# A change to a kernel

A Trainium2 kernel in Tile for eight cores. Each change is traced through the code before it is run; then its result is given, and at the end why.

## The reference

~~~python
import math
import jax, jax.numpy as jnp
from jax import lax
import numpy as np
D_MODEL = 1024
BATCH = 1
SEQ = 1024
DEPTH = 1
D_CONV = D_MODEL
CONV_WIDTH = 3
N_HEADS = 16
HEAD_DIM = 64
D_ATTN = N_HEADS * HEAD_DIM
ATTN_PATTERNS = ((128, 1), (512, 4), (2048, 16))
QB = 128
IN_COLS = 4 * D_CONV + 4 * D_ATTN + 2 * D_MODEL
EPS = 1e-6
kernel_name = "hybrid_gated_shortconv_dilated_alibi_attn"
def rms_norm(x, g):
    xf = x.astype(jnp.float32)
    y = xf * lax.rsqrt(jnp.mean(xf * xf, axis=-1, keepdims=True) + EPS)
    return (y * g.astype(jnp.float32)).astype(x.dtype)
def alibi_slopes(n_heads):
    return jnp.exp2(-8.0 * jnp.arange(1, n_heads + 1, dtype=jnp.float32) / n_heads)
def causal_depthwise_conv(u, w):
    return lax.conv_general_dilated(
        u, w.astype(u.dtype)[:, None, :], window_strides=(1,),
        padding=[(CONV_WIDTH - 1, 0)],
        dimension_numbers=("NWC", "WIO", "NWC"),
        feature_group_count=u.shape[-1])
def dilated_window_attention(q, k, v, window, dilation, slopes):
    B, S, H, Dh = q.shape
    d = dilation
    win = window // dilation
    assert win == QB
    L = S // d
    nb = -(-L // QB)
    Lp = nb * QB
    def to_sub(t):
        t = t.reshape(B, L, d, H, Dh)
        return jnp.pad(t, ((0, 0), (0, Lp - L), (0, 0), (0, 0), (0, 0)))
    qs = (to_sub(q) * (Dh ** -0.5)).reshape(B, nb, QB, d, H, Dh)
    def key_blocks(t):
        tp = jnp.pad(to_sub(t), ((0, 0), (QB, 0), (0, 0), (0, 0), (0, 0)))
        prev = tp[:, :Lp].reshape(B, nb, QB, d, H, Dh)
        cur = tp[:, QB:QB + Lp].reshape(B, nb, QB, d, H, Dh)
        return jnp.concatenate([prev, cur], axis=2)
    kb = key_blocks(k)
    vb = key_blocks(v)
    s = jnp.einsum("bnqrhe,bnkrhe->bnrhqk", qs, kb,
                   preferred_element_type=jnp.float32)
    q_loc = jnp.arange(QB)[:, None] + QB
    k_loc = jnp.arange(2 * QB)[None, :]
    delta = q_loc - k_loc
    key_sub = jnp.arange(nb)[:, None] * QB - QB + jnp.arange(2 * QB)[None, :]
    valid = ((delta >= 0) & (delta <= win))[None] & (key_sub >= 0)[:, None, :]
    bias = -slopes[:, None, None] * (d * delta).astype(jnp.float32)[None]
    s = jnp.where(valid[None, :, None, None], s + bias, -jnp.inf)
    m = jnp.max(s, axis=-1, keepdims=True)
    p = jnp.exp(s - m)
    den = jnp.sum(p, axis=-1)
    lse = m[..., 0] + jnp.log(den)
    o = jnp.einsum("bnrhqk,bnkrhe->bnqrhe", p, vb.astype(jnp.float32))
    o = o / jnp.transpose(den, (0, 1, 4, 2, 3))[..., None]
    o = o.reshape(B, Lp, d, H, Dh)[:, :L].reshape(B, S, H, Dh)
    lse = jnp.transpose(lse, (0, 1, 4, 2, 3)).reshape(B, Lp, d, H)[:, :L].reshape(B, S, H)
    return o, lse
def mixture_of_dilations(q, k, v, slopes):
    outs, lses = [], []
    for window, dilation in ATTN_PATTERNS:
        o, lse = dilated_window_attention(q, k, v, window, dilation, slopes)
        outs.append(o)
        lses.append(lse)
    alpha = jax.nn.softmax(jnp.stack(lses, axis=0), axis=0)
    o = jnp.sum(alpha[..., None] * jnp.stack(outs, axis=0), axis=0)
    return o.astype(q.dtype)
def hybrid_mixer(h, w_in, b_merge, conv_w, w_out_conv, w_out_attn, w_o):
    B, S, _ = h.shape
    proj = jnp.einsum("bsd,dc->bsc", h, w_in)
    splits = np.cumsum([D_CONV] * 4 + [D_ATTN] * 4 + [D_MODEL])
    xc, bg, cg, zc, q, k, v, za, g_conv, g_attn = jnp.split(proj, splits, axis=-1)
    c = causal_depthwise_conv(cg * xc, conv_w)
    y_conv = jnp.einsum("bsc,cd->bsd", jax.nn.silu(zc) * bg * c, w_out_conv)
    shp = (B, S, N_HEADS, HEAD_DIM)
    o = mixture_of_dilations(q.reshape(shp), k.reshape(shp), v.reshape(shp),
                             alibi_slopes(N_HEADS)).reshape(B, S, D_ATTN)
    y_attn = jnp.einsum("bsc,cd->bsd", jax.nn.silu(za) * o, w_out_attn)
    g_conv = jax.nn.sigmoid(g_conv + b_merge[:D_MODEL])
    g_attn = jax.nn.sigmoid(g_attn + b_merge[D_MODEL:])
    merged = g_conv * y_conv + g_attn * y_attn
    return jnp.einsum("bsd,de->bse", merged, w_o)
def setup_float32(seed: int = 0) -> dict:
    key = jax.random.key(0)
    ks = jax.random.split(key, 10)
    f32 = jnp.float32
    x = jax.random.normal(ks[0], (BATCH, SEQ, D_MODEL), f32)
    norm_g = 1.0 + 0.02 * jax.random.normal(ks[1], (DEPTH, D_MODEL), f32)
    w_in = jax.random.normal(ks[2], (DEPTH, D_MODEL, IN_COLS), f32) * D_MODEL ** -0.5
    b_merge = 0.01 * jax.random.normal(ks[3], (DEPTH, 2 * D_MODEL), f32)
    conv_w = jax.random.normal(ks[4], (DEPTH, CONV_WIDTH, D_CONV), f32) * CONV_WIDTH ** -0.5
    w_out_conv = jax.random.normal(ks[5], (DEPTH, D_CONV, D_MODEL), f32) * D_CONV ** -0.5
    w_out_attn = jax.random.normal(ks[6], (DEPTH, D_ATTN, D_MODEL), f32) * D_ATTN ** -0.5
    w_o = jax.random.normal(ks[7], (DEPTH, D_MODEL, D_MODEL), f32) * D_MODEL ** -0.5
    final_g = 1.0 + 0.02 * jax.random.normal(ks[8], (D_MODEL,), f32)
    return {"x": x, "norm_g": norm_g, "w_in": w_in, "b_merge": b_merge,
            "conv_w": conv_w, "w_out_conv": w_out_conv, "w_out_attn": w_out_attn,
            "w_o": w_o, "final_g": final_g}
def reference_float32(x, norm_g, w_in, b_merge, conv_w, w_out_conv, w_out_attn, w_o, final_g):
    h = x
    for layer in range(DEPTH):
        u = rms_norm(h, norm_g[layer])
        h = h + hybrid_mixer(u, w_in[layer], b_merge[layer], conv_w[layer],
                             w_out_conv[layer], w_out_attn[layer], w_o[layer])
    return rms_norm(h, final_g)
_drawn_inputs = setup_float32
def setup_float32(seed=0):
    import zlib
    import numpy as np
    out = dict(_drawn_inputs(seed))
    spreads = {}
    factors = {'norm_g': 3.994, 'b_merge': 29.547, 'final_g': 8.952}
    for name, (base, spread) in spreads.items():
        noise = np.random.default_rng([zlib.crc32(name.encode()), seed]).standard_normal(out[name].shape)
        drawn = base * np.exp(spread * noise) if base else spread * noise
        out[name] = __import__('jax').numpy.asarray(drawn.astype(out[name].dtype))
    for name, factor in factors.items():
        out[name] = (out[name] * factor).astype(out[name].dtype)
    return out
def setup_inputs():
    return {k: jnp.asarray(v).astype(jnp.bfloat16) for k, v in setup_float32(0).items()}
def reference(**inputs):
    out = reference_float32(**{k: v.astype(jnp.float32) for k, v in inputs.items()})
    return jax.tree.map(lambda v: v.astype(jnp.bfloat16), out)
~~~

## The kernel

This version passes the check below.

~~~python
import numpy as np
import concourse.bass as bass
from concourse import mybir
from concourse.masks import make_identity
from concourse.libnrt import PhysicalAddress
from concourse.replica_groups import get_dma_mask_from_physical
AF = mybir.ActivationFunctionType
ALU = mybir.AluOpType
BF = mybir.dt.bfloat16
F32 = mybir.dt.float32
F32R = mybir.dt.float32r
G8 = [list(range(8))]
EPS = 1e-6
NEG = -1.0e30
AGROUPS = (((0, 4), (4, 8)), ((0, 8),))
BGROUPS = (((1, 4), (4, 8)), ((1, 4), (4, 8)))
PIECES = tuple((k, k + 1) for k in range(8))
PSEM = (0, 1, 2, 3, 4, 5, 6, 12)
ALL = ("core_a", "core_b", "hbm")
ORDER = (3, 2, 1, 0, 7, 6, 5, 4)
ARRIVE = {6: 13.7, 7: 16.7, 2: 18.1, 0: 19.6, 3: 21.2, 1: 22.7, 8: 24.2, 9: 25.7}
LAT = 0.13
DBG = 0
XA = 656
RSAT = 2
UPOOL = (7,)
STEPS = (((0, 2), (2, 4), (4, 6), (6, 8)), ((0, 2), (2, 4), (4, 5), (5, 6), (6, 8)))
QKAT = 13.7
TWO = ("mm", "lg0", "lg1", "p0", "p1", "pts0", "pts1", "th3")
class Op:
    pass
class Sched:
    def __init__(self, slots):
        self.ops, self.free = [], {r: [0.0] * n for r, n in slots.items()}
        self.now = None
    def op(self, eng, dur, fn, deps=(), at=0.0, prio=0.0, acq=(), rel=()):
        o = Op()
        o.eng, o.dur, o.fn, o.at, o.prio, o.acq, o.rel = eng, dur, fn, at, prio, acq, list(rel)
        o.deps = [d for d in deps if d is not None]
        o.n, o.end = len(self.ops), None
        self.ops.append(o)
        return o
    def hold(self, slot, o):
        self.free[slot][0] = None
        o.slot = {slot: 0}
        o.taker = {slot: o}
        o.rel.append(slot)
    def link(self):
        taken = set()
        for o in self.ops:
            o.slot = getattr(o, "slot", {})
            o.taker = getattr(o, "taker", {})
            for r in o.rel:
                seen, wave = set(), [o]
                while r not in o.taker:
                    wave = [d for w in wave for d in w.deps if d not in seen]
                    seen.update(wave)
                    for d in wave:
                        if r in d.acq and (r, d.n) not in taken:
                            taken.add((r, d.n))
                            o.taker[r] = d
                            break
    def next(self, r):
        return min(((t, i) for i, t in enumerate(self.free[r]) if t is not None), default=None)
    def buf(self, r):
        return f"{r}_{self.now.slot[r]}"
    def emit(self, clock):
        self.link()
        todo = list(self.ops)
        while todo:
            best = None
            for eng, now in clock.items():
                ready = []
                for o in todo:
                    if o.eng != eng or any(d.end is None for d in o.deps) or any(self.next(r) is None for r in o.acq):
                        continue
                    t = max([o.at] + [d.end + (LAT if d.eng != eng else 0.0) for d in o.deps])
                    t = max([t] + [self.next(r)[0] + LAT for r in o.acq])
                    ready.append((t, o))
                if not ready:
                    continue
                first = min(t for t, _ in ready)
                start = max(first, now if eng != "NET" else 0.0)
                _, _, t, o = min((o.prio, o.n, t, o) for t, o in ready if t <= start + 1e-9)
                start = max(t, start)
                if best is None or (start, o.n) < best[:2]:
                    best = (start, o.n, o)
            start, _, o = best
            for r in o.acq:
                o.slot[r] = self.next(r)[1]
                self.free[r][o.slot[r]] = None
            o.end = start + o.dur
            if o.eng != "NET":
                clock[o.eng] = o.end
            for r in o.rel:
                self.free[r][o.taker[r].slot[r]] = o.end
            todo.remove(o)
            if DBG: print("%8.3f %7.3f %s %s" % (start, o.dur, o.eng, o.prio))
            self.now = o
            if o.fn is not None:
                o.fn()
        return clock
def input_shard_spec():
    return {"conv_w": (None, None, ALL), "x": (None, ALL, None)}
def _tables():
    q = np.arange(128)[:, None]
    j = np.arange(1024)[None, :]
    delta = q + 896 - j
    c = np.zeros(delta.shape, np.int64)
    for window, d in ((128, 1), (512, 4), (2048, 16)):
        c += (delta >= 0) & (delta % d == 0) & (delta <= window)
    logc = np.where(c > 0, np.log(np.maximum(c, 1).astype(np.float64)), NEG).astype(np.float32)
    slopes = np.exp2(-8.0 * np.arange(1, 17) / 16).astype(np.float32)
    sl = np.zeros((128, 16), np.float32)
    sl[:, :] = -slopes[None, :]
    pair = (np.arange(128)[:, None] % 32 == np.arange(128)[None, :] % 32).astype(np.float32)
    return logc, sl, pair
def kernel(tc, ins, outs):
    nc = tc.nc
    logc_np, sl_np, pair_np = _tables()
    logc_d = nc.inline_tensor(logc_np)
    sl_d = nc.inline_tensor(sl_np)
    pair_d = nc.inline_tensor(pair_np)
    x, w_in = ins["x"][0], ins["w_in"][0]
    out = outs[0][0]
    with (
        tc.sbuf_pool(name="const", bufs=1) as cp,
        tc.sbuf_pool(name="work", bufs=2) as wp2,
        tc.sbuf_pool(name="slots", bufs=1) as wp,
        tc.psum_pool(name="ps", bufs=1) as ps,
    ):
        ub = cp.tile([128, 8192], BF, name="ub")
        uh = [
            ub[:, a * 1024 : b * 1024].rearrange("p (r k s) -> p r k s", r=8, k=b - a) for a, b in PIECES
        ]
        rsrow = cp.tile([1, 8, 128], F32R, name="rsrow")
        rb = [cp.tile([128, 8, 64], BF, name=f"rb{i}") for i in range(2)]
        ra = [cp.tile([128, 8, 64], BF, name=f"ra{i}") for i in range(2)]
        rg = [[cp.tile([128, 8, 64], BF, name=f"rg{i}{t}") for t in range(2)] for i in range(2)]
        od = nc.dram_tensor("o_all", [2, 2, 8, 32, 1024], BF)[:, :, :, :, :]
        xd = nc.dram_tensor("x_all", [1024, 1024], BF)[:, :]
        with tc.collective(
            replica_groups=G8,
            shared_outs=[*uh] + [t[:] for t in (rsrow, *rb, *ra, *rg[0], *rg[1])] + [xd, od],
            sems=13,
        ) as cc:
            with tc.manual_schedule():
                _body(tc, nc, cc, cp, wp, wp2, ps, ins, x, w_in, out, pair_d, sl_d, logc_d, ub, uh, rsrow, rb, ra, rg, xd, od)
def _body(tc, nc, cc, cp, wp, wp2, ps, ins, x, w_in, out, pair_d, sl_d, logc_d, ub, uh, rsrow, rb, ra, rg, xd, od):
    xo = cp.tile([128, 1024], BF, name="xo")
    nc.sync.dma_start(out=xo[:, 0:XA], in_=x[:, 0:XA])
    grow = cp.tile([8, 128], BF, name="grow")
    nc.scalar.dma_start(out=grow[:], in_=ins["norm_g"][0].rearrange("(k p) -> k p", k=8))
    nc.scalar.dma_start(out=xo[:, XA:1024], in_=x[:, XA:1024])
    warm = cp.tile([128, 512], BF, name="warm")
    nc.vector.memset(warm[:], 0.0)
    mhalf = cp.tile([128, 1], F32, name="mhalf")
    nc.vector.memset(mhalf[:], -0.5)
    epst = cp.tile([128, 1], F32, name="epst")
    nc.vector.memset(epst[:], EPS)
    tiny = cp.tile([128, 1], F32, name="tiny")
    nc.scalar.activation(tiny[:], mhalf[:], AF.Sqrt, scale=-1.0)
    idn = cp.tile([128, 128], BF, name="idn")
    make_identity(nc, idn[:])
    idn_r = cp.tile([128, 128], F32R, name="idn_r")
    nc.gpsimd.tensor_copy(idn_r[:], idn[:])
    ones = cp.tile([1, 128], F32, name="ones")
    nc.vector.memset(ones[:], 1.0)
    ones_r = cp.tile([1, 128], F32R, name="ones_r")
    nc.vector.tensor_copy(ones_r[:], ones[:])
    pid = nc.sync.partition_id()
    wvz = cp.tile([128, 8, 256], BF, name="wvz")
    wst = {g: cp.tile([128, 8, 128], BF, name=f"w{g}")[:] for g in (0, 1, 2, 3, 4, 5, 8, 9)}
    wst[6] = wvz[:, :, 0:128]
    wst[7] = wvz[:, :, 128:256]
    def load_w(g, k0=0, k1=8):
        return nc.sync.dma_start(
            out=wst[g][:, k0:k1, :],
            in_=w_in[k0 * 128 : k1 * 128, bass.ds(pid * 128 + g * 1024, 128)].rearrange("(k p) c -> p k c", p=128),
        )
    load_w(4, 0, 3)
    load_w(5, 0, 3)
    xr = cp.tile([128, 1024], BF, name="xr")
    nc.gpsimd.memset(xr[0:64, :], 0.0)
    xq = [cp.tile([128, 256], BF, name=f"xq{c}") for c in range(2)]
    pair = cp.tile([128, 128], F32, name="pair")
    wps = ps.tile([128, 512], F32, name="mm_0")
    def warm_up(*widths):
        for w in widths:
            nc.tensor.matmul(wps[:, 0:w], warm[:, 0:128], warm[:, 0:w], start=True, stop=True)
    ss = cp.tile([128, 2], F32, name="ss")
    rt = cp.tile([128, 1], F32, name="rt")
    rs = cp.tile([128, 1], F32R, name="rs")
    rs_row = cp.tile([1, 128], F32R, name="rs_row")
    junk = wp.tile([128, 1024], BF, name="junk", tag="p0_0")
    warm_up(512, 512, 512, 512)
    gps = ps.tile([128, 8], BF, name="o")
    nc.tensor.transpose(gps[:], grow[:], idn[0:8, 0:8])
    gf = cp.tile([128, 8], F32, name="gf")
    nc.vector.tensor_copy(gf[:], gps[:])
    nc.scalar.activation(junk[:, 0:XA], xo[:, 0:XA], AF.Square, scale=1.0 / 32, accum_out=ss[:, 0:1])
    tps = [
        ps.tile([128, k1 - k0, 128], BF, name=t) for (k0, k1), t in zip(PIECES[:5], ("pt", "s0", "s1", "o", "mm_1"))
    ]
    uss = [cp.tile([128, k1 - k0, 128], BF, name=f"us{j}") for j, (k0, k1) in enumerate(PIECES)]
    def turn(j, *widths):
        for k in range(*PIECES[j]):
            nc.tensor.transpose(tps[j][:, k - PIECES[j][0], :], xo[:, k * 128 : (k + 1) * 128], idn[:])
        warm_up(*widths)
    def evict(j, act):
        for k in range(*PIECES[j]):
            o, i, g = uss[j][:, k - PIECES[j][0], :], tps[j][:, k - PIECES[j][0], :], gf[:, k : k + 1]
            if act:
                nc.scalar.activation(o, i, AF.Copy, scale=g)
            else:
                nc.vector.tensor_scalar(o, i, g, None, ALU.mult)
    unmet = {}
    def sent(sem, inc, dst, last=True):
        total, dsts = unmet.pop(sem, (0, []))
        total, dsts = total + inc, [*dsts, dst]
        if last:
            cc.wait_inc(cc.sems[sem], total, acquire=dsts)
        else:
            unmet[sem] = total, dsts
    def send(j):
        inc = cc.remote_dma_broadcast_einops(
            uh[j], uss[j][:], remote_sem=cc.sems[PSEM[j]], repeat="R p k s -> S p R k s"
        )
        sent(PSEM[j], inc, uh[j])
    def more_w(k0, k1):
        for g in (4, 5):
            nc.gpsimd.memset(wst[g][:, k0 : k0 + 1, 0:2], 0.0)
            load_w(g, k0, k1)
    turn(0, 256)
    evict(0, False)
    send(0)
    turn(1, 256)
    evict(1, False)
    send(1)
    more_w(3, 6)
    nc.vector.tensor_tensor_reduce(
        junk[:, XA:1024], xo[:, XA:1024], xo[:, XA:1024], 1.0 / 1024, EPS, ALU.mult, ALU.add, ss[:, 1:2]
    )
    turn(2, 256)
    turn(3, 256)
    turn(4, 256)
    evict(3, True)
    evict(2, False)
    send(2)
    nc.scalar.activation(rt[:], ss[:, 0:1], AF.Sqrt, bias=ss[:, 1:2])
    with nc.allow_low_precision(reason="the rows' scales are rounded once, to 12 bits"):
        nc.vector.reciprocal(rs[:], rt[:])
    rest = ps.tile([128, 3, 128], BF, name="pt")
    tps.extend(rest[:, j : j + 1, :] for j in range(3))
    turn(5)
    turn(6)
    turn(7, 256)
    evict(5, True)
    evict(4, False)
    evict(6, True)
    evict(7, True)
    rp = ps.tile([1, 128], F32, name="o")
    nc.tensor.matmul(rp[:], rs[:], idn_r[:], start=True, stop=True)
    nc.vector.tensor_copy(rs_row[:], rp[:])
    inc = cc.remote_dma_broadcast_einops(rsrow[:], rs_row[:], remote_sem=cc.sems[7], repeat="R p f -> S p R f")
    cc.wait_inc(cc.sems[7], inc, acquire=[rsrow[:]])
    send(3)
    send(4)
    more_w(6, 8)
    send(5)
    send(6)
    send(7)
    nc.gpsimd.memset(wvz[:, 0:1, 0:2], 0.0)
    load_w(6, 0, 4)
    load_w(6, 4, 8)
    nsl = cp.tile([128, 2], F32, name="nsl")
    nc.sync.dma_start(out=nsl[:], in_=sl_d[:, bass.ds(pid * 2, 2)])
    logc = cp.tile([128, 1024], F32, name="logc")
    nc.gpsimd.memset(logc[:, 0:2], 0.0)
    nc.sync.dma_start(out=logc[:], in_=logc_d[:, :])
    load_w(7)
    load_w(2)
    load_w(0)
    cw = cp.tile([128, 3], BF, name="cw")
    nc.sync.dma_start(out=cw[:], in_=ins["conv_w"][0].rearrange("t p -> p t"))
    load_w(3)
    load_w(1)
    bm = cp.tile([128, 2], BF, name="bm")
    for t in range(2):
        nc.sync.dma_start(
            out=bm[:, t : t + 1],
            in_=ins["b_merge"][0][bass.ds(pid * 128 + t * 1024, 128)].rearrange("(p o) -> p o", o=1),
        )
    load_w(8)
    load_w(9)
    wo = []
    for n in ("w_out_attn", "w_out_conv"):
        t = cp.tile([128, 8, 1024], BF, name=n)
        nc.sync.dma_start(out=t[:], in_=ins[n][0].rearrange("(k p) e -> p k e", p=128))
        wo.append(t)
    woa, woc = wo
    wof = ub[:].rearrange("p (k e) -> p k e", k=8)
    fg = cp.tile([128, 256], BF, name="fg")
    for q in range(4):
        nc.sync.dma_start(
            out=fg[q * 32 : (q + 1) * 32, :],
            in_=ins["final_g"][q * 256 : (q + 1) * 256].unsqueeze(0).broadcast_to((32, 256)),
        )
    nc.sync.dma_start(out=pair[:], in_=pair_d[:, :])
    pair_r = cp.tile([128, 128], F32R, name="pair_r")
    pid2 = nc.partition_id([mybir.EngineType.SP, mybir.EngineType.Activation, mybir.EngineType.Pool])
    delta = wp.tile([128, 1024], F32, name="lg0_0")
    nc.gpsimd.iota(delta[:], [[-1, 1024]], base=896, channel_multiplier=1, allow_small_or_imprecise_dtypes=True)
    def of_k(tiles, k):
        j = next(j for j, (a, b) in enumerate(PIECES) if a <= k < b)
        return tiles[j][:, :, k - PIECES[j][0], :]
    un = [cp.tile([128, 8, b - a, 128], BF, name=f"un{i}") for i, (a, b) in enumerate(PIECES)]
    def ut(k, r0, r1):
        return of_k(un, k)[:, r0:r1, :]
    sc = Sched({t: 2 if t in TWO else 1 for t in ("s0", "s1", "pt", "o", *TWO)})
    op = sc.op
    def psum(tag, shape, dt=F32):
        return ps.tile(shape, dt, name=sc.buf(tag) if tag in TWO else tag)
    qT = cp.tile([128, 1024], BF, name="qT")
    kT = cp.tile([128, 1024], BF, name="kT")
    pq = ps.tile([128, 1024], F32, name="s0")
    pk = ps.tile([128, 1024], F32, name="s1")
    rsf = wp.tile([128, 1024], F32, name="rsf", tag="lg1_0")
    rsh = wp.tile([128, 8, 128], BF, name="rsh", tag="p1_0")
    def spread_scales():
        rps = []
        for hf in range(2):
            rps.append(ps.tile([128, 4, 128], F32, name=f"mm_{hf}"))
            nc.tensor.matmul(rps[hf][:], ones_r[:], rsrow[:, hf * 4 : hf * 4 + 4, :], start=True, stop=True)
        for hf in range(2):
            (nc.scalar.copy, nc.vector.tensor_copy)[hf](rsh[:, hf * 4 : hf * 4 + 4, :], rps[hf][:])
        for hf in range(2):
            nc.scalar.copy(rsf[:, hf * 512 : hf * 512 + 512], rps[hf][:].rearrange("p r s -> p (r s)"))
    for i, (k0, k1) in enumerate(PIECES):
        for p, g in ((pq, 4), (pk, 5)):
            for hf in range(2):
                for k in range(k0, k1):
                    nc.tensor.matmul(
                        p[:, hf * 512 : (hf + 1) * 512],
                        wst[g][:, k, :],
                        of_k(uh, k)[:, hf * 4 : hf * 4 + 4, :],
                        start=k == 0,
                        stop=k == 7,
                    )
        if i == RSAT:
            spread_scales()
    for k in range(8):
        (nc.gpsimd if k in UPOOL else nc.vector).tensor_tensor(of_k(un, k), of_k(uh, k), rsh[:], ALU.mult)
    def qk_evict(hf):
        hc = slice(hf * 512, (hf + 1) * 512)
        return (
            op("DVE", 0.6, lambda: nc.vector.tensor_tensor(kT[:, hc], pk[:, hc], rsf[:, hc], ALU.mult), at=QKAT),
            op(
                "DVE",
                0.6,
                lambda: nc.vector.scalar_tensor_tensor(qT[:, hc], pq[:, hc], 0.125, rsf[:, hc], ALU.mult, ALU.mult),
                at=QKAT,
            ),
        )
    ev0, ev1 = qk_evict(0), qk_evict(1)
    sc.hold("s0", ev1[1])
    sc.hold("s1", ev1[0])
    vb = cp.tile([128, 8, 128], BF, name="vb")
    sz = cp.tile([128, 8, 128], BF, name="sz")
    expset = op("ACT", 1.3, None, deps=[ev0[1], ev1[1]])
    def seq_unit(w, i0, at, prio):
        box = []
        def part(j):
            if j == 0:
                box.append(psum("mm", [128, 4, 128]))
            for k in range(8):
                nc.tensor.matmul(
                    box[0][:, j, :],
                    ut(k, i0 + j, i0 + j + 1).rearrange("p r s -> p (r s)"),
                    w[:, k, :],
                    start=k == 0,
                    stop=k == 7,
                )
        last = None
        for j in range(4):
            last = op("PE", 0.526, lambda j=j: part(j), deps=[last], at=at, prio=prio, acq=["mm"] if j == 0 else [])
        return last, box
    def unit(g, hf, prio):
        box = []
        def part(k0):
            if k0 == 0:
                box.append(psum("mm", [128, 512]))
            for k in range(k0, k0 + 2):
                nc.tensor.matmul(
                    box[0][:], wst[g][:, k, :], ut(k, hf * 4, hf * 4 + 4), start=k == 0, stop=k == 7
                )
        last = None
        for k0 in range(0, 8, 2):
            last = op(
                "PE", 0.526, lambda k0=k0: part(k0), deps=[last], at=ARRIVE[g], prio=prio, acq=["mm"] if k0 == 0 else []
            )
        return last, box
    v_done = {}
    sz_done = {}
    def v_unit(i0):
        pe, box = seq_unit(wst[6], i0, ARRIVE[6], 1)
        v_done[i0] = op("DVE", 0.6, lambda: nc.vector.tensor_copy(vb[:, i0 : i0 + 4, :], box[0][:]), deps=[pe], rel=["mm"], prio=1)
    def za_unit(i0, prio):
        pe, box = seq_unit(wst[7], i0, ARRIVE[7], prio)
        th = []
        def tanh():
            th.append(wp.tile([128, 4, 128], BF, name="th", tag=sc.buf("th3")))
            nc.scalar.activation(th[0][:], box[0][:], AF.Tanh, scale=0.5)
        t = op("ACT", 0.48, tanh, deps=[pe, expset], prio=prio, acq=["th3"])
        sz_done[i0] = op(
            "DVE",
            0.6,
            lambda: nc.vector.scalar_tensor_tensor(sz[:, i0 : i0 + 4, :], th[0][:], 1.0, box[0][:], ALU.add, ALU.mult),
            deps=[t],
            rel=["mm", "th3"],
            prio=prio,
        )
    v_unit(0)
    v_unit(4)
    za_unit(0, 3)
    za_unit(4, 30)
    bias = [None, None]
    def make_bias(h):
        bias[h] = cp.tile([128, 1024], F32, name=f"bias{h}")
        nc.vector.scalar_tensor_tensor(bias[h][:], delta[:], nsl[:, h : h + 1], logc[:], ALU.mult, ALU.add)
    b_done = [op("DVE", 1.2, lambda h=h: make_bias(h), at=15.2, prio=2) for h in range(2)]
    u = cp.tile([128, 1026], BF, name="u")
    nc.gpsimd.memset(u[:, 0:2], 0.0)
    cwf = cp.tile([128, 3], F32, name="cwf")
    cw_done = op("DVE", 0.07, lambda: nc.vector.tensor_copy(cwf[:], cw[:]), at=21.0, prio=29)
    bmh = cp.tile([128, 2], F32, name="bmh")
    bm_done = op("DVE", 0.07, lambda: nc.vector.tensor_scalar(bmh[:], bm[:], 0.5, None, ALU.mult), at=25.0, prio=29)
    recv = {}
    u_done = []
    def conv(hf, prio):
        b0 = hf * 512
        cgs, cv, th2, szc = [], [], [], []
        def e_cg():
            cgs.append(wp2.tile([128, 512], BF, name="cgs"))
            nc.scalar.copy(cgs[0][:], bcg[0][:])
        def e_xc():
            nc.vector.tensor_tensor(u[:, 2 + b0 : 514 + b0], bxc[0][:], cgs[0][:], ALU.mult)
        def tap0():
            cv.append(wp2.tile([128, 512], F32, name="cv"))
            nc.gpsimd.tensor_scalar(cv[0][:], u[:, b0 : b0 + 512], cwf[:, 0:1], None, ALU.mult)
        def tap(t):
            nc.vector.scalar_tensor_tensor(
                cv[0][:], u[:, b0 + t : b0 + t + 512], cwf[:, t : t + 1], cv[0][:], ALU.mult, ALU.add
            )
        def e_th():
            th2.append(wp2.tile([128, 512], F32, name="th2"))
            nc.scalar.activation(th2[0][:], bzc[0][:], AF.Tanh, scale=0.5)
        def e_zc():
            szc.append(wp2.tile([128, 512], F32, name="szc"))
            nc.vector.scalar_tensor_tensor(szc[0][:], th2[0][:], 1.0, bzc[0][:], ALU.add, ALU.mult)
        sa = cp.tile([128, 512], BF, name=f"sa{hf}")
        def e_bg():
            nc.vector.scalar_tensor_tensor(szc[0][:], szc[0][:], 0.5, bbg[0][:], ALU.mult, ALU.mult)
        def e_sa():
            nc.vector.tensor_tensor(sa[:], szc[0][:], cv[0][:], ALU.mult)
        def send():
            inc = cc.remote_dma_broadcast_einops(
                ra[hf][:], sa[:], remote_sem=cc.sems[9 + hf], rearrange="R p (S s) -> S p R s"
            )
            sent(9 + hf, inc, ra[hf][:], False)
        pcg, bcg = unit(2, hf, prio)
        o1 = op("ACT", 0.48, e_cg, deps=[pcg, expset], rel=["mm"], prio=prio)
        pxc, bxc = unit(0, hf, prio)
        o2 = op("DVE", 0.6, e_xc, deps=[pxc, o1, *u_done], rel=["mm"], prio=prio)
        u_done.append(o2)
        o3 = op("POOL", 1.6, tap0, deps=[o2, cw_done], prio=prio)
        o4 = op("DVE", 0.66, lambda: tap(1), deps=[o3], prio=prio + 1)
        o5 = op("DVE", 0.66, lambda: tap(2), deps=[o4], prio=prio + 1)
        pzc, bzc = unit(3, hf, prio)
        o6 = op("ACT", 0.48, e_th, deps=[pzc, expset], prio=prio)
        o7 = op("DVE", 0.6, e_zc, deps=[o6], rel=["mm"], prio=prio)
        pbg, bbg = unit(1, hf, prio)
        o8 = op("DVE", 0.6, e_bg, deps=[pbg, o7], rel=["mm"], prio=prio)
        o9 = op("DVE", 0.6, e_sa, deps=[o8, o5], prio=prio)
        o10 = op("POOL", 0.2, send, deps=[o9], prio=prio)
        sent_c.append(o10)
    sent_c = []
    tanhs = []
    def gates(hf, prios):
        done = []
        for t in (1, 0):
            prio = prios[t]
            sg = cp.tile([128, 512], BF, name=f"sg{hf}{t}")
            pe, box = unit(8 + t, hf, prio)
            th3 = []
            def tanh(t=t, th3=th3, box=box):
                th3.append(wp.tile([128, 512], BF, name="th3", tag=sc.buf("th3")))
                nc.scalar.activation(th3[0][:], box[0][:], AF.Tanh, bias=bmh[:, t : t + 1], scale=0.5)
            def fin(sg=sg, th3=th3):
                nc.vector.tensor_scalar(sg[:], th3[0][:], 0.5, 0.5, ALU.mult, ALU.add)
            def send(t=t, sg=sg):
                sem = 11 if hf and t == 0 else 9 + hf
                inc = cc.remote_dma_broadcast_einops(
                    rg[hf][t][:], sg[:], remote_sem=cc.sems[sem], rearrange="R p (S s) -> S p R s"
                )
                sent(sem, inc, rg[hf][t][:], t == 0 or hf == 1)
                if hf == t == 0:
                    load_x()
            o1 = op("ACT", 0.6, tanh, deps=[pe, expset, bm_done], rel=["mm"], acq=["th3"], prio=prio)
            tanhs.append(o1)
            o2 = op("DVE", 0.25, fin, deps=[o1], rel=["th3"], prio=prio)
            done.append(op("POOL", 0.2, send, deps=[o2, *done, sent_b[hf], sent_c[hf], None if hf else sent_x], prio=prio))
        for k, o in ((("g", hf, 0), done[1]), (("g", hf, 1), done[1 - hf]), (("a", hf), done[1 - hf])):
            recv[k] = op("NET", 3.0, None, deps=[o])
        if hf:
            recv["b", 1] = op("NET", 3.0, None, deps=[done[0]])
        else:
            recv["x"] = op("NET", 6.0, None, deps=[done[1]])
        return done
    ogT = cp.tile([128, 8, 128], BF, name="ogT")
    ogs = {0: [], 1: []}
    qz = [cp.tile([128, 256], BF, name=f"qz{h}") for h in range(2)]
    for h in range(2):
        nc.gpsimd.memset(qz[h][64 - h * 64 : 128 - h * 64, :], 0.0)
    def make_qz():
        for h in range(2):
            hs = slice(h * 64, (h + 1) * 64)
            nc.gpsimd.tensor_copy(qz[h][hs, :], qT[hs, 0:256])
    qz_done = op("POOL", 1.0, make_qz, deps=[ev0[1]], prio=1)
    shared = {}
    def attend(qb, prio):
        n = (qb + 1) * 128
        off = 512 if qb == 2 else 0
        i0 = qb // 4 * 4
        s, p, pts = [None, None], [None, None], [None, None]
        st = {}
        def qk():
            for c0 in range(0, n, 512):
                for h in range(2):
                    hs = slice(h * 64, (h + 1) * 64)
                    if c0 == 0:
                        s[h] = psum(f"s{h}", [128, 1024])
                    c1 = min(c0 + 512, n)
                    if qb < 2:
                        nc.tensor.matmul(s[h][:, :n], qz[h][:, qb * 128 : n], kT[:, :n], start=True, stop=True)
                    else:
                        nc.tensor.matmul(s[h][:, c0:c1], qT[hs, qb * 128 : n], kT[hs, c0:c1], start=True, stop=True)
            if qb == 3:
                for h in range(2):
                    hs = slice(h * 64, (h + 1) * 64)
                    nc.tensor.matmul(s[h][:, 512:896], qT[hs, 256:384], kT[hs, 0:384], start=True, stop=True)
        def mx(h):
            st["lg", h] = wp.tile([128, 1024], F32, name=f"lg{h}", tag=sc.buf(f"lg{h}"))
            st["m", h] = cp.tile([128, 1], F32, name=f"m{h}_{qb}")
            nc.vector.tensor_tensor_reduce(
                st["lg", h][:, :n],
                s[h][:, off : off + n],
                bias[h][:, 896 - qb * 128 : 1024],
                -1.0,
                3.0e38,
                ALU.add,
                ALU.min,
                st["m", h][:],
            )
        def ex(h):
            p[h] = wp.tile([128, 1024], BF, name=f"p{h}", tag=sc.buf(f"p{h}"))
            st["den", h] = cp.tile([128, 1], F32, name=f"den{h}_{qb}")
            nc.scalar.activation(
                p[h][:, :n], st["lg", h][:, :n], AF.Exp, bias=st["m", h][:], scale=-1.0, accum_out=st["den", h][:]
            )
        def rd(h):
            st["rden", h] = cp.tile([128, 1], F32, name=f"rden{h}_{qb}")
            nc.vector.reciprocal(st["rden", h][:], st["den", h][:])
        def tr(h):
            st["pt", h] = psum("pt", [128, 1024], BF)
            for kb in range(qb + 1):
                ks = slice(kb * 128, (kb + 1) * 128)
                nc.tensor.transpose(st["pt", h][:, ks], p[h][:, ks], idn[:])
        def cpy(h):
            pts[h] = wp.tile([128, 1024], BF, name=f"pts{h}", tag=sc.buf(f"pts{h}"))
            (nc.vector.tensor_copy, nc.scalar.copy)[h](pts[h][:, :n], st["pt", h][:, :n])
        def pv(h):
            if h == 0:
                st["o"] = psum("o", [128, 128])
            hs = slice(h * 64, (h + 1) * 64)
            for kb in range(qb + 1):
                ks = slice(kb * 128, (kb + 1) * 128)
                nc.tensor.matmul(st["o"][:, hs], pts[h][:, ks], vb[:, kb, hs], start=kb == 0, stop=kb == qb)
        def scale(h):
            if h == 0:
                st["og"] = cp.tile([128, 128], BF, name=f"og_{qb}")
            hs = slice(h * 64, (h + 1) * 64)
            nc.vector.scalar_tensor_tensor(
                st["og"][:, hs], st["o"][:, hs], st["rden", h][:], sz[:, qb, hs], ALU.mult, ALU.mult
            )
        def out_t():
            st["ot"] = psum("o", [128, 128], BF)
            nc.tensor.transpose(st["ot"][:], st["og"][:], idn[:])
        def out_c():
            nc.scalar.activation(ogT[:, qb, :], st["ot"][:], AF.Copy, scale=0.5)
        k = n / 1024
        if qb == 2:
            s, o_qk, before = shared["s"]
        else:
            d = 1.052 * k if qb < 2 else 0.22 + 0.526 * k + (0.2 if qb == 3 else 0.0)
            o_qk = op("PE", d, qk, deps=[*ev0, *ev1, qz_done if qb < 2 else None], prio=prio, acq=["s0", "s1"])
            before = [None, None]
        o_ex, o_rd, o_pv = [], [], []
        o_mx = [
            op("DVE", 0.07 + 1.07 * k, lambda h=h: mx(h), deps=[o_qk, b_done[h], before[h]], prio=prio, rel=[f"s{h}"] if qb != 3 else [], acq=[f"lg{h}"])
            for h in range(2)
        ]
        if qb == 3:
            shared["s"] = (s, o_qk, o_mx)
        o_cp = []
        for h in range(2):
            o_ex.append(op("ACT", 0.28 + 0.85 * k, lambda h=h: ex(h), deps=[o_mx[h], expset], prio=prio, acq=[f"p{h}"], rel=[f"lg{h}"]))
            o_rd.append(op("DVE", 0.08, lambda h=h: rd(h), deps=[o_ex[h]], prio=prio))
            o_tr = op("PE", 0.526 * k, lambda h=h: tr(h), deps=[o_ex[h]], prio=prio, acq=["pt"], rel=[f"p{h}"])
            o_cp.append(
                op(
                    ("DVE", "ACT")[h],
                    (0.07 + 0.53 * k, 0.06 + 0.85 * k)[h],
                    lambda h=h: cpy(h),
                    deps=[o_tr],
                    prio=prio,
                    rel=["pt"],
                    acq=[f"pts{h}"],
                )
            )
        for h in range(2):
            o_pv.append(
                op(
                    "PE",
                    0.01 + 0.265 * k,
                    lambda h=h: pv(h),
                    deps=[o_cp[h], v_done[0], v_done[i0], *o_pv],
                    prio=prio,
                    acq=["o"] if h == 0 else [],
                    rel=[f"pts{h}"],
                )
            )
        o_sc = []
        for h in range(2):
            o_sc.append(
                op(
                    "DVE",
                    0.2,
                    lambda h=h: scale(h),
                    deps=[o_rd[h], o_pv[1], sz_done[i0], *o_sc],
                    prio=prio,
                    rel=["o"] if h == 1 else [],
                )
            )
        o_t = op("PE", 0.066, out_t, deps=o_sc, prio=prio - 0.5, acq=["o"])
        ogs[qb // 4].append(op("ACT", 0.16, out_c, deps=[o_t], prio=prio - 0.5, rel=["o"]))
    for i, qb in enumerate(ORDER):
        attend(qb, 4 + i)
    def send_attn(hf):
        inc = cc.remote_dma_broadcast_einops(
            rb[hf][:],
            ogT[:, hf * 4 : hf * 4 + 4, :].rearrange("p a b -> p (a b)"),
            remote_sem=cc.sems[(8, 10)[hf]],
            rearrange="R p (S s) -> S p R s",
        )
        sent((8, 10)[hf], inc, rb[hf][:], hf == 0)
    sent_b = []
    for hf in range(2):
        o1 = op("POOL", 0.2, lambda hf=hf: send_attn(hf), deps=ogs[hf], prio=0)
        if hf == 0:
            recv["b", 0] = op("NET", 3.0, None, deps=[o1])
        sent_b.append(o1)
    def send_x():
        inc = cc.remote_dma_broadcast_einops(xd, xo[:], remote_sem=cc.sems[9], repeat="R p f -> S (R p) f")
        sent(9, inc, xd, False)
    def load_x():
        nc.sync.dma_start(out=xr[64:128, :], in_=xd[bass.ds(pid * 64 + 512, 64), :])
        for c in range(2):
            for q in range(4):
                nc.sync.dma_start(
                    out=xq[c][q * 32 : (q + 1) * 32, :],
                    in_=xd[bass.ds(pid * 64 + c * 32, 32), q * 256 : (q + 1) * 256],
                )
    def load_wo():
        nc.gpsimd.tensor_copy(pair_r[:], pair[:])
        nc.gpsimd.memset(wof[:, 0:1, 0:2], 0.0)
        for k0, k1 in ((0, 4), (4, 8)):
            nc.sync.dma_start(
                out=wof[:, k0:k1, :],
                in_=ins["w_o"][0][k0 * 128 : k1 * 128, :].rearrange("(k p) e -> p k e", p=128),
            )
    sent_x = op("POOL", 0.2, send_x, deps=[sent_b[0]], prio=0)
    conv(0, 40)
    g0 = gates(0, (45, 44))
    op("POOL", 0.2, load_wo, deps=g0, prio=45)
    conv(1, 50)
    gates(1, (51, 51))
    mgs, gas = {}, {}
    def y_piece(hf, r0, rn, w, src, t, c, tag, deps, at, prio, fine=None):
        box = []
        rows = slice(r0, r0 + rn)
        d = 0.526 * rn / 64
        def part(m0):
            if m0 == c or fine:
                box.append(psum(tag if m0 == c else fine, [128, 4, rn]))
            for m_ in range(m0, m0 + 2):
                for k in range(8):
                    nc.tensor.matmul(
                        box[-1][:, m_ - c, :],
                        w[:, k, m_ * 128 : (m_ + 1) * 128],
                        src[:, k, rows],
                        start=k == 0,
                        stop=k == 7,
                    )
        def gate(j0=0, j1=4):
            if j0 == 0:
                gas[hf, r0, c, t] = cp.tile([128, 4, rn], F32, name=f"g{t}{c}")
            js = slice(j0, j1)
            nc.vector.tensor_tensor(
                gas[hf, r0, c, t][:, js, :], box[j0 // 2 if fine else 0][:, js, :], rg[hf][t][:, c + j0 : c + j1, rows], ALU.mult
            )
        def merge(j0=0, j1=4):
            if j0 == 0:
                mgs[hf, r0, c] = cp.tile([128, 4, rn], BF, name=f"mg{c}")
            js = slice(j0, j1)
            nc.vector.tensor_tensor(
                mgs[hf, r0, c][:, js, :], gas[hf, r0, c, 1][:, js, :], gas[hf, r0, c, 0][:, js, :], ALU.add
            )
        o1 = op("PE", d, lambda: part(c), deps=deps, at=at, prio=prio, acq=[tag])
        o2 = op("PE", d, lambda: part(c + 2), deps=[o1], prio=prio, acq=[fine] if fine else [])
        if fine:
            return [
                op(
                    "DVE",
                    0.2,
                    lambda f=f, j=j: f(j, j + 2),
                    deps=[(o1, o2)[j // 2], recv["g", hf, t]],
                    prio=prio + i * 0.1,
                    rel=[] if i else [fine if j else tag],
                )
                for j in (0, 2)
                for i, f in enumerate((gate, merge))
            ][-1]
        e = 0.07 + 0.27 * rn / 64
        o3 = op("DVE", e, gate, deps=[o2, recv["g", hf, t]], prio=prio, rel=[tag])
        return op("DVE", e, merge, deps=[o3], prio=prio) if t == 0 else o3
    def y_rows(hf, r0, rn, tags, prios):
        a0 = y_piece(hf, r0, rn, woa, rb[hf], 1, 0, tags[0], [recv["b", hf]], 32.9, prios[0])
        a1 = y_piece(hf, r0, rn, woa, rb[hf], 1, 4, tags[1], [recv["b", hf], a0], 32.9, prios[0])
        c0 = y_piece(hf, r0, rn, woc, ra[hf], 0, 0, tags[2], [recv["a", hf], a0], 39.2, prios[1])
        c1 = y_piece(hf, r0, rn, woc, ra[hf], 0, 4, tags[3], [recv["a", hf], a1], 39.2, prios[1], "s0" if hf else None)
        return c0, c1
    def z_rows(hf, tz, tp, mdone, mg, prios, zero):
        yos, done, zs, sums, weighed = [], [], [], [], []
        fs = [cp.tile([128, 2], F32R, name=f"fs{hf}{c}") for c in range(1 + hf)]
        fr = [cp.tile([128, 2], F32, name=f"fr{hf}{c}") for c in range(1 + hf)]
        if hf:
            for f in fs:
                nc.gpsimd.tensor_copy(f[:], epst[:, 0:1].broadcast_to((128, 2)))
        def finish(i, cs, deps):
            pf = []
            def pairs():
                pf.append(psum(tp[i], list(fs[i].shape)))
                nc.tensor.matmul(pf[0][:], pair_r[:], fs[i][:], start=True, stop=True)
            def last(c, j):
                nc.vector.tensor_scalar(yos[c][:], zgs[c][:], fr[i][:, j : j + 1], None, ALU.mult)
            p = 1 + i
            o5 = op("PE", 0.24, pairs, deps=deps, prio=p, acq=[tp[i]])
            o6 = op("ACT", 0.2, lambda: nc.scalar.activation(fr[i][:], pf[0][:], AF.Sqrt, bias=epst[:]), deps=[o5, sq_set], prio=p, rel=[tp[i]])
            o7 = op("DVE", 0.08, lambda: nc.vector.reciprocal(fr[i][:], fr[i][:]), deps=[o6], prio=p)
            for j, c in enumerate(cs):
                done.append(op("DVE", 0.3, lambda c=c, j=j: last(c, j), deps=[o7, weighed[c]], prio=p))
        zgs = [cp.tile([128, 256], BF if hf else F32, name=f"zg{hf}{c}") for c in range(2)]
        for c in range(2):
            yos.append(cp.tile([128, 256], BF, name=f"yo{hf}{c}"))
            box = []
            def first(c=c, box=box):
                box.append(psum(tz, [128, 256]))
                for q in range(4):
                    nc.tensor.matmul(
                        box[0][q * 32 : (q + 1) * 32, :],
                        idn[:, 64 + c * 32 : 96 + c * 32],
                        xr[:, q * 256 : (q + 1) * 256],
                        start=True,
                        stop=False,
                        tile_position=(0, q * 32),
                    )
            def part(k0, k1, box=box, c=c):
                if hf == 0 and k0 == 0:
                    box.append(psum(tz, [128, 256]))
                for k in range(k0, k1):
                    for q in range(4):
                        nc.tensor.matmul(
                            box[0][q * 32 : (q + 1) * 32, :],
                            mg(c, k),
                            wof[:, k, q * 256 : (q + 1) * 256],
                            start=hf == 0 and k == 0,
                            stop=k == 7,
                            tile_position=(0, q * 32),
                        )
            def add_x(c=c, box=box):
                nc.vector.tensor_tensor(zgs[c][:], box[0][:], xq[c][:], ALU.add)
            def square(c=c, box=box):
                junk2 = wp2.tile([128, 256], BF, name=f"junk2_{c}")
                acc = fs[0][:, c : c + 1] if hf == 0 else fs[c][:, 0:1]
                with nc.allow_low_precision(reason="the finished sum is rounded once, to 12 bits, for the sum over quarters"):
                    nc.scalar.activation(
                        junk2[:], (zgs[c] if hf == 0 else box[0])[:], AF.Square, scale=1.0 / 32, accum_out=acc
                    )
            def weigh(c=c, box=box):
                nc.vector.tensor_tensor(zgs[c][:], (zgs[c] if hf == 0 else box[0])[:], fg[:], ALU.mult)
            p = 1 + c
            o2 = op("PE", 0.13, first, deps=[recv["x"], *zero], prio=prios[c] - 3, acq=[tz]) if hf else None
            for k0, k1 in STEPS[hf and c]:
                o2 = op(
                    "PE",
                    0.131 * (k1 - k0),
                    lambda f=part, k0=k0, k1=k1: f(k0, k1),
                    deps=[o2, mdone[c][k0 // 4], *zs],
                    at=57.0,
                    prio=prios[c],
                    acq=[tz] if hf == 0 and k0 == 0 else [],
                )
            zs = [o2]
            if hf == 0:
                o2 = op("DVE", 0.34, add_x, deps=[o2, recv["x"]], prio=p, rel=[tz])
            o3 = op("ACT", 0.3 if hf else 0.36, square, deps=[o2], prio=p)
            sums.append(o3)
            weighed.append(op("DVE", 0.34, weigh, deps=[o2, o3], prio=p, rel=[tz] if hf else []))
            if hf:
                finish(c, [c], [o3])
        if hf == 0:
            finish(0, [0, 1], sums)
        return yos, done
    sq_set = op(
        "ACT", 1.3, lambda: nc.scalar.activation(tiny[:], mhalf[:], AF.Sqrt, scale=-1.0), deps=[*tanhs, *ogs[1]], prio=51
    )
    m0 = y_rows(0, 0, 64, ["mm"] * 4, (47, 47))
    yo0, y0_done = z_rows(
        0, "mm", ("o", "o"), (m0, m0), lambda c, k: mgs[0, 0, k // 4 * 4][:, k % 4, c * 32 : c * 32 + 32], (52, 52.1), m0
    )
    def chip_core(pa, rank):
        cores = (PhysicalAddress.from_phys(pa.phys - pa.phys % 8 + i, pa.node_id) for i in range(8))
        return next(c for c in cores if c.to_logical() % 8 == rank)
    def mask_of(src, dst):
        return 0xFFFF if src.phys == dst.phys else get_dma_mask_from_physical(src.phys, dst.phys)
    def to_first(hf, yos, groups, sem0):
        for arm in tc.SwitchCoreId([mybir.EngineType.Pool], n=128):
            me = arm.logical % 8
            dst = chip_core(arm.pa, 0)
            sem = sem0
            for c in range(2):
                if me < groups[c][0][0]:
                    sem += len(groups[c])
                    continue
                cc.remote_dma(
                    od[hf, c, me].rearrange("p (q f) -> q p f", q=4),
                    yos[c][:],
                    remote_sem=cc.sems[sem + next(i for i, (r0, r1) in enumerate(groups[c]) if r0 <= me < r1)],
                    pid=dst.pnc,
                    routing_id=dst.rid,
                    dma_engine_mask=mask_of(arm.pa, dst),
                )
                sem += len(groups[c])
            sem = sem0
            if me == 0:
                for c in range(2):
                    for r0, r1 in groups[c]:
                        n = sum(mask_of(chip_core(arm.pa, r), dst).bit_count() for r in range(r0, r1))
                        cc.wait_inc(cc.sems[sem], n, acquire=[od[hf, c, r0:r1]])
                        sem += 1
    def send_a():
        to_first(0, yo0, AGROUPS, 0)
    a_sent = op("POOL", 0.2, send_a, deps=y0_done, prio=52)
    m1 = y_rows(1, 0, 64, ["s0", "s1", "pt", "o"], (65, 65))
    yo1, y1_done = z_rows(
        1, "mm", ("s0", "s1"), (m1, m1), lambda c, k: mgs[1, 0, k // 4 * 4][:, k % 4, c * 32 : c * 32 + 32], (80, 80.1), y0_done
    )
    op("POOL", 0.0, None, deps=[*y1_done, a_sent, sq_set])
    sc.emit({"PE": 13.7, "DVE": 13.6, "ACT": 13.0, "POOL": 14.0, "NET": 0.0})
    for t in yo0:
        nc.gpsimd.memset(t[:, 0:2], 0.0)
    to_first(1, yo1, BGROUPS, 3)
    rows = out.rearrange("(h r c p) e -> h c r p e", h=2, r=8, c=2)
    def store(queue, hf, c, groups):
        for r0, r1 in groups[c]:
            queue.dma_start(out=rows[hf, c, r0:r1], in_=od[hf, c, r0:r1])
    def own(queue, c):
        queue.dma_start(out=rows[1, c, 0].rearrange("p (q f) -> q p f", q=4), in_=yo1[c][:])
    with tc.If(pid2 == 0):
        store(nc.sync, 0, 0, AGROUPS)
        store(nc.sync, 0, 1, AGROUPS)
    with tc.If(pid2 == 0):
        own(nc.sync, 0)
        own(nc.gpsimd, 1)
        store(nc.sync, 1, 0, BGROUPS)
        store(nc.scalar, 1, 1, BGROUPS)
~~~

## The check

Each version is built for the chip and then run in the instruction-level simulator with its race detector on. The run must end, and the outputs must be finite and agree with the reference within bounds. A version can fail by a data race, a semaphore race, a deadlock, NaN or inf, wrong values, a read of memory that it has not written, or a refusal by the build. The simulator fills memory that was never written with NaN and refuses most reads of bytes that still belong to an earlier tile. Tile gives a tile its slot at its first write; tiles of one tag take their slots in the order in which the code first writes them, while other ready work may be reordered; a deadlock over slots is found when the kernel is built. The race detector takes semaphore waits and drains, with what follows from them, as order. Queue order serves between TensorE's matmuls and transposes, except in the row-tile case below; on another engine it does not order a compute instruction's write after an earlier compute instruction's read, whatever the distance. It also counts as data races, when nothing orders them, two engines on one PSUM bank and 32-partition quadrant, reads included; two matmuls from different row tiles of one tiling mode into one bank and quadrant; and two Pool instructions in which different Q7 cores both read or both write the same 16 partitions, the cores being counted from each operand's start partition. A wait on an engine's compute instruction covers its earlier compute instructions. Most reads of SBUF or PSUM bytes last written under another tensor's name are refused, padding included.

## Change 1, to the kernel above

~~~diff
--- before.py
+++ after.py
@@ -12,7 +12,7 @@
 G8 = [list(range(8))]
 EPS = 1e-6
 NEG = -1.0e30
-AGROUPS = (((0, 4), (4, 8)), ((0, 8),))
+AGROUPS = (((1, 4), (4, 8)), ((1, 8),))
 BGROUPS = (((1, 4), (4, 8)), ((1, 4), (4, 8)))
 PIECES = tuple((k, k + 1) for k in range(8))
 PSEM = (0, 1, 2, 3, 4, 5, 6, 12)
@@ -271,8 +271,7 @@
     send(6)
     send(7)
     nc.gpsimd.memset(wvz[:, 0:1, 0:2], 0.0)
-    load_w(6, 0, 4)
-    load_w(6, 4, 8)
+    load_w(6)
     nsl = cp.tile([128, 2], F32, name="nsl")
     nc.sync.dma_start(out=nsl[:], in_=sl_d[:, bass.ds(pid * 2, 2)])
     logc = cp.tile([128, 1024], F32, name="logc")
@@ -684,7 +683,7 @@
     def load_wo():
         nc.gpsimd.tensor_copy(pair_r[:], pair[:])
         nc.gpsimd.memset(wof[:, 0:1, 0:2], 0.0)
-        for k0, k1 in ((0, 4), (4, 8)):
+        for k0, k1 in ((0, 8),):
             nc.sync.dma_start(
                 out=wof[:, k0:k1, :],
                 in_=ins["w_o"][0][k0 * 128 : k1 * 128, :].rearrange("(k p) e -> p k e", p=128),
@@ -885,13 +884,15 @@
     def store(queue, hf, c, groups):
         for r0, r1 in groups[c]:
             queue.dma_start(out=rows[hf, c, r0:r1], in_=od[hf, c, r0:r1])
-    def own(queue, c):
-        queue.dma_start(out=rows[1, c, 0].rearrange("p (q f) -> q p f", q=4), in_=yo1[c][:])
+    def own(queue, hf, c):
+        queue.dma_start(out=rows[hf, c, 0].rearrange("p (q f) -> q p f", q=4), in_=(yo0, yo1)[hf][c][:])
     with tc.If(pid2 == 0):
+        for c in range(2):
+            own(nc.sync, 0, c)
         store(nc.sync, 0, 0, AGROUPS)
         store(nc.sync, 0, 1, AGROUPS)
     with tc.If(pid2 == 0):
-        own(nc.sync, 0)
-        own(nc.gpsimd, 1)
+        own(nc.sync, 1, 0)
+        own(nc.gpsimd, 1, 1)
         store(nc.sync, 1, 0, BGROUPS)
         store(nc.scalar, 1, 1, BGROUPS)
~~~

### Trace

1. The diff, hunk by hunk.
 - `AGROUPS`: rank 0 leaves both first groups. c=0 becomes (1,4),(4,8) and c=1 becomes (1,8). This touches `od[0, c]` and semaphores 0, 1 and 2 in `to_first(0, ...)`.
 - `load_w(6)`: two half loads into `wvz[:, :, 0:128]` become one.
 - `load_wo`: two half loads into `wof` (a view of `ub`) become one over k 0..8.
 - `own`: takes `hf` and reads `(yo0, yo1)[hf][c]`. Two new stores on `nc.sync` in the first `If` read `yo0[0]` and `yo0[1]` and write `rows[0, c, 0]`. The calls for half 1 gain an argument.

2. Groups and semaphores. `to_first` skips a rank where `me < groups[c][0][0]`.
 - Rank 0: c=0 tests 0 < 1, sem goes 0 to 2, continue. c=1 tests 0 < 1, sem goes 2 to 3. It sends nothing for half 0.
 - Rank 1: c=0 matches r0=1, index 0, semaphore 0. c=1 uses semaphore 2.
 - Rank 5: c=0 matches (4,8), index 1, semaphore 1. c=1 uses semaphore 2.
 - Rank 7: the same as rank 5.
 - Do the waits on rank 0 still count what arrives? `n = sum(mask_of(chip_core(arm.pa, r), dst).bit_count() for r in range(r0, r1))` runs over 1..3 on semaphore 0, 4..7 on 1 and 1..7 on 2, which are the senders just listed. The removed self-send took its 16-bit mask out of both sides. Half 1 starts at `sem0` 3 as before, and half 0 still ends below 3, with two plus one semaphores. The counts close.

3. Is the slot `od[0, c, 0]` read though no one writes it now? `store` reads `od[hf, c, r0:r1]`, with ranges 1:4, 4:8 and 1:8 for half 0. Index 0 is not read. The acquire lists use the same ranges. No unwritten DRAM is read. The output rows of rank 0 in half 0 now come only from `own`.

4. `load_w(6)`. The memset `nc.gpsimd.memset(wvz[:, 0:1, 0:2], 0.0)` precedes it and writes k=0, columns 0 and 1. The full load overwrites k 0..7, columns 0..127, memset bytes included, and the tracked write-after-write places it after the memset. The shape [128, 8, 128] is that of `load_w(7)`, with 128 partitions outermost. The readers `ut(k, ...)` against `wst[6][:, k, :]` come later in the code and wait on this DMA. Every k was loaded before and is loaded now. Closed.

5. `load_wo`. The loop is `((0, 8),)`, so one trip: `wof[:, 0:8, :]` from `w_o` rows 0 to 1024, rearranged to [128, 8, 1024]. That is the shape of the `woa` load. The bytes are all of `ub`, whose earlier readers are the projection matmuls and the products into `un`. All of them are issued ahead of `sc.emit`, and the load is one of its ops, so Tile orders the write behind those reads. Each half-load reader `wof[:, k, ...]` now waits for the whole DMA, which is time only. Closed.

6. The new `own(nc.sync, 0, c)`. Shapes: `rows` is h c r p e with p=32 and e=1024. `rows[0, c, 0]` is [32, 1024], and as "q p f" it is [4, 32, 256]. The source `yo0[c][:]` is [128, 256] in BF, as allocated in `z_rows` for hf=0. Partition q*32+p holds columns q*256 to q*256+255 of row p. That matches the layout `to_first` writes to `od` with the same rearrange, and that of the existing half-1 call. A plain SBUF to DRAM copy on SP is legal, with no cast. It writes output rows 0 to 31 for c=0 and 32 to 63 for c=1. The `store` calls write r from 1 upward, so the destinations are disjoint.

7. What does `yo0[c]` hold when these DMAs read it? Its writers, in code order:
 - `last`: `nc.vector.tensor_scalar(yos[c][:], zgs[c][:], fr[i][:, j : j + 1], None, ALU.mult)` inside `sc.emit`, which writes all 256 columns.
 - after `sc.emit(...)`: `for t in yo0:` / `nc.gpsimd.memset(t[:, 0:2], 0.0)`, which writes columns 0 and 1 of all 128 partitions with zero, for both tiles.
 In the kernel before the change, every reader of `yo0` was a `remote_dma` in `send_a`, issued before that memset. The zeroing destroyed bytes already sent, and served to make Pool wait for those reads.

8. Does the new read come before or after the memset? The order of lines is `sc.emit`, the memsets, `to_first(1, yo1, BGROUPS, 3)`, `rows = ...`, then the `If` with `own(nc.sync, 0, c)`. The DMA is traced after the memset, so Tile makes it a read-after-write and has SP wait for Pool. Could the read slip ahead of the memset? No: tracked dependencies keep program order between a write and a later read of the same bytes, and that also excludes a race. On every schedule the store sees zeros in columns 0 and 1.

9. Does anything rewrite those columns, or the output, afterwards? `yo0` has no later writer. `rows[0, c, 0]` has no other store, since `AGROUPS` now starts at 1. So on rank 0 the output rows 0 to 63 get zero at columns 0, 1, 256, 257, 512, 513, 768 and 769 (q*256 and q*256+1 for four q). That is 64 x 8 = 512 elements. The memset is outside any `If` and so runs on rank 0.

10. Size of the error. The reference value there is a normalized row times `final_g`. The latter is near 1 drawn, then multiplied by 8.952, so a typical magnitude is about 9. Zero against 9 is far outside rounding for an element. The bound's form is not printed. As a share of the whole output, 512 of 1048576 elements gives a relative root-mean-square error near sqrt(0.00049) = 2.2 percent, so a loose aggregate bound could miss it, while an element-wise one would not. The values are finite.

11. Remaining places. `own(nc.sync, 1, 0)` and `own(nc.gpsimd, 1, 1)` select `yo1[0]` and `yo1[1]`, as before. No memset touches `yo1` after its last write. No SBUF or PSUM tile is added. On ranks other than 0 the `If` bodies do not run, and their `yo0` sends in `send_a` precede the memset, which waits for them.

12. Weighing. The groups, waits and merged loads hold. The one fault is that the added stores read `yo0` after `nc.gpsimd.memset(t[:, 0:2], 0.0)` has cleared two columns. It is ordered, so not a race; written under the same name, so not a stale or unwritten read; and finite. It is certain on every schedule. The forecast is wrong values in 512 elements of output rows 0 to 63, with the only doubt being how tight the bound is.

Verdict before the run: it gives wrong values (chance of passing: 6 in 100).

### Result

The version gave wrong values.

~~~text
AssertionError: relative error 2.438874e-02 > 2e-2
assert 0.024388740378911002 < 0.02
~~~

## Trying a fix

Steps 8 and 9 found this fault. The message's relative error 2.438874e-02 exceeds the bound 2e-2, in line with step 10's 2.2 percent plus ordinary rounding. The Pool write to `yo0` must keep its wait for the sends yet preserve the values that `own(nc.sync, 0, c)` reads.

~~~diff
--- before.py
+++ after.py
@@ -879,5 +879,5 @@
     sc.emit({"PE": 13.7, "DVE": 13.6, "ACT": 13.0, "POOL": 14.0, "NET": 0.0})
     for t in yo0:
-        nc.gpsimd.memset(t[:, 0:2], 0.0)
+        nc.gpsimd.tensor_copy(t[:, 0:2], t[:, 0:2])
     to_first(1, yo1, BGROUPS, 3)
     rows = out.rearrange("(h r c p) e -> h c r p e", h=2, r=8, c=2)
~~~

Copying the two columns onto themselves keeps the same write footprint, so Pool still waits for the sends that read `yo0`, and the later stores see the finished BF values. The new Pool read waits for `last` on the Vector engine. Source and destination start at the same partition, so each Q7 core touches only its own rows. The small risk is a refusal of an exact in-place copy; no tile or count is added. Chance of passing: 90 in 100.

The patched version passed the check.

The run confirms that preserved columns bring the output within the bound; it was not run on a chip. The patch cures the fault: `tensor_copy` writes the same bytes with their own values and keeps the Pool write behind the sends. It gives up no part of the change, and adds a Pool read of `yo0` that waits for `last`. Writing the half-0 `own` calls ahead of the loop is another place to mend.

## Why change 1 failed

The deciding rule comes from the code and tracked program order: a read written after an overlapping write receives what that write left. Before the change no `remote_dma` in `send_a` came after the memset, and rank 0's rows went through `od[0, 0, 0:4]` and `od[0, 1, 0:8]`. A chip running the same ordered instructions would also store zeros: harm (not run).

The trace in hindsight. Step 7 found the clearing write after `last`, and step 8 decided the case by putting the stores behind it. Step 9's count of elements and its list of columns recount correctly. Step 10's open doubt, that "a loose aggregate bound could miss it", is settled: the error exceeds the bound by about a fifth. The patched version keeps the new groups, both merged loads and the new stores, which supports steps 2 to 6 in the simulator.

To carry over. When a change adds a reader of an old buffer, list every later write to it, including small memsets placed only to make an engine wait, and check whether the new read falls after one of them.
